# A change to a kernel

A Trainium2 kernel in Tile. Each change is traced through the code before it is run; then its result is given, and at the end why.

## The inputs

From the reference program:

~~~python
D_MODEL = 1024
BATCH = 1
SEQ = 512
DEPTH = 1
CHUNK = 64
PLE_DIM = 256
EPS = 1e-6
D_SGU = 1024
SGU_BLOCK = 128
SGU_HEADS = 8
SGU_HEAD_DIM = D_SGU // SGU_HEADS
D_CONV = 1024
CONV_WIDTH = 31
D_POOL = 1024
POOL_WINDOWS = (2, 4, 8, 16)
POOL_GROUPS = len(POOL_WINDOWS)
POOL_GROUP_DIM = D_POOL // POOL_GROUPS
N_BRANCH = 3
D_IN = 2 * D_SGU + 2 * D_CONV + D_POOL + N_BRANCH * D_MODEL
SPLITS = (2 * D_SGU, 2 * D_SGU + 2 * D_CONV, 2 * D_SGU + 2 * D_CONV + D_POOL)
D_FF = -(-8 * D_MODEL // (3 * 256)) * 256
kernel_name = "hybrid_sgu_conformer_pool_block"
_drawn_inputs = setup_inputs
def setup_inputs(seed: int = 0) -> dict:
    key = jax.random.key(seed)
    ks = jax.random.split(key, 32)
    f32 = jnp.float32
    def nrm(k, shape, scale):
        return jax.random.normal(k, shape, f32) * scale
    def gain(k, shape):
        return 1.0 + 0.05 * jax.random.normal(k, shape, f32)
    L = DEPTH
    return {
        "x": nrm(ks[0], (BATCH, SEQ, D_MODEL), 1.0),
        "p": nrm(ks[1], (DEPTH, BATCH, SEQ, PLE_DIM), 1.0),
        "g_mix_pre": gain(ks[2], (L, D_MODEL)),
        "w_in": nrm(ks[3], (L, D_MODEL, D_IN), D_MODEL ** -0.5),
        "w_sgu_s": nrm(ks[4], (L, SGU_HEADS, SGU_BLOCK, SGU_BLOCK), SGU_BLOCK ** -0.5),
        "b_sgu_s": 1.0 + 0.1 * jax.random.normal(ks[5], (L, SGU_HEADS, SGU_BLOCK), f32),
        "g_sgu_v": gain(ks[6], (L, D_SGU)),
        "b_sgu_v": nrm(ks[7], (L, D_SGU), 0.02),
        "w_sgu_out": nrm(ks[8], (L, D_SGU, D_MODEL), D_SGU ** -0.5),
        "w_dw": nrm(ks[9], (L, CONV_WIDTH, 1, D_CONV), CONV_WIDTH ** -0.5),
        "b_dw": nrm(ks[10], (L, D_CONV), 0.02),
        "g_conv_ln": gain(ks[11], (L, D_CONV)),
        "b_conv_ln": nrm(ks[12], (L, D_CONV), 0.02),
        "w_conv_out": nrm(ks[13], (L, D_CONV, D_MODEL), D_CONV ** -0.5),
        "w_pool": nrm(ks[14], (L, POOL_GROUPS, POOL_GROUP_DIM, POOL_GROUP_DIM), POOL_GROUP_DIM ** -0.5),
        "s_pool": 1.0 + 0.1 * jax.random.normal(ks[15], (L, D_POOL), f32),
        "w_pool_out": nrm(ks[16], (L, D_POOL, D_MODEL), D_POOL ** -0.5),
        "w_out": nrm(ks[17], (L, D_MODEL, D_MODEL), D_MODEL ** -0.5),
        "g_mix_post": gain(ks[18], (L, D_MODEL)),
        "g_ffn_pre": gain(ks[19], (L, D_MODEL)),
        "w_ffn_in": nrm(ks[20], (L, D_MODEL, 2 * D_FF), D_MODEL ** -0.5),
        "w_ffn_out": nrm(ks[21], (L, D_FF, D_MODEL), D_FF ** -0.5),
        "g_ffn_post": gain(ks[22], (L, D_MODEL)),
        "w_ple": nrm(ks[23], (L, PLE_DIM, D_MODEL), PLE_DIM ** -0.5),
        "w_ple_gate": nrm(ks[24], (L, D_MODEL, D_MODEL), D_MODEL ** -0.5),
    }
def setup_inputs(seed=0):
    import zlib
    import numpy as np
    out = dict(_drawn_inputs(seed))
    spreads = {}
    factors = {'g_sgu_v': 3.367, 'b_sgu_v': 8.0, 'b_dw': 3.926, 'g_conv_ln': 2.706, 'b_conv_ln': 8.0}
    for name, (base, spread) in spreads.items():
        noise = np.random.default_rng([zlib.crc32(name.encode()), seed]).standard_normal(out[name].shape)
        drawn = base * np.exp(spread * noise) if base else spread * noise
        out[name] = __import__('jax').numpy.asarray(drawn.astype(out[name].dtype))
    for name, factor in factors.items():
        out[name] = (out[name] * factor).astype(out[name].dtype)
    return out
~~~

## The kernel

This version passes the check below.

~~~python
from contextlib import ExitStack, contextmanager
import concourse.bass as bass
import concourse.tile as tile
from concourse import mybir
from concourse._compat import with_exitstack
F32 = mybir.dt.float32
F32R = mybir.dt.float32r
BF16 = mybir.dt.bfloat16
I32 = mybir.dt.int32
AF = mybir.ActivationFunctionType
ALU = mybir.AluOpType
PSUM = bass.MemoryType.PSUM
P = 128
T = 512
H = 256
D = 1024
KT = D // P
NB = T // P
Q = 32
NQ = P // Q
WIDTH = 31
DFF = 2816
FT = DFF // P
EPS = 1e-6
WINDOWS = (2, 4, 8, 16)
GROUPS = (0, 1, 2, 3)
RSQRT_SEED = 1597404670.0
RSQRT_C1, RSQRT_C2, RSQRT_S = 1.50821101, 0.50740908, 0.375 ** 0.2
HALVES = (slice(0, H), slice(H, T))
FULL = slice(0, T)
VECS = (
    "g_mix_pre", "b_dw", "g_conv_ln", "b_conv_ln", "s_pool",
    "g_mix_post", "g_ffn_pre", "g_ffn_post", "b_sgu_s",
)
N_VEC = len(VECS) * KT
N_RAW = 3
N_FIRST = 2 * N_RAW * P
N_WARM = 8
TAPS = (4, 4, 5, 2, 5)
TAPS_U = 4
X_AHEAD = (1, 2, 4, 8, 8, 8, 8, 8)
DMA_K = 5
STAT_K, STAT_A, STAT_H = 3, 14, 7
K_HALF = 3
MIX_CUT = ((0,), (1,))
MIX_SUM = (0, 1)
PLE_STAT = 2
PLE_CUT = {4: (0,), 5: (1,), 6: (2, 3, 4, 5, 6, 7)}
class InOrder:
    def __init__(self, tc):
        self.tc, self.on = tc, False
    def engine(self, engine):
        order = self
        class Engine:
            def __getattr__(self, name):
                op = getattr(engine, name)
                def call(*args, **kw):
                    inst = op(*args, **kw)
                    return order.tc.keep_in_program_order(inst) if order.on else inst
                return call
        return Engine()
    @contextmanager
    def __call__(self, on=True):
        was, self.on = self.on, on
        yield
        self.on = was
@with_exitstack
def hybrid_block(
    ctx: ExitStack,
    tc: tile.TileContext,
    xT, pT, vecs, gb_v, w_first, w_sgu, w_mix, w_pool, w_ffn_in, w_ffn_out, w_ple, w_ple_gate, out,
):
    nc = tc.nc
    order = InOrder(tc)
    dve, act_e = order.engine(nc.vector), order.engine(nc.scalar)
    pe_order = InOrder(tc)
    pe = pe_order.engine(order.engine(nc.tensor))
    dram = ctx.enter_context(tc.tile_pool(name="dram", bufs=KT, space=bass.MemoryType.DRAM))
    const = ctx.enter_context(tc.tile_pool(name="const", bufs=1))
    stream = ctx.enter_context(tc.tile_pool(name="stream", bufs=3))
    wide = ctx.enter_context(tc.tile_pool(name="wide", bufs=2))
    act = ctx.enter_context(tc.tile_pool(name="act", bufs=8))
    tmp = ctx.enter_context(tc.tile_pool(name="tmp", bufs=6))
    stat = ctx.enter_context(tc.tile_pool(name="stat", bufs=2))
    psum = ctx.enter_context(tc.tile_pool(name="psum", bufs=7, space=PSUM))
    def bank(name):
        return psum.tile([P, T], F32, tag="ps", name=name)
    def wide_tile(name):
        return wide.tile([P, KT, T], F32, tag="wide", name=name)
    def slot(tag, name, dt=F32R, shape=(2, T)):
        return act.tile([P, *shape], dt, tag=tag, name=name, bufs=6 if tag == "tm" else 8)
    def t2(name, n=T):
        return tmp.tile([P, n], F32, tag="t2", name=name)
    def row(name):
        return stat.tile([P, T], F32, tag="row", name=name)
    vec = const.tile([P, N_VEC + WIDTH * KT], F32, name="vec")
    x_all = wide_tile("x_all")
    first_all = wide.tile([P, KT * T], F32, tag="wide", name="first_all")
    first_raw = []
    def first_cuts(k):
        return ((0, 2 * P), (2 * P, N_FIRST)) if k == 0 else ((0, N_FIRST),)
    nc.scalar.dma_start(out=vec[:, :N_VEC], in_=vecs[:, :N_VEC])
    x_ahead = 0
    for k in range(KT):
        if k < 5:
            first_raw.append(first_all[:, k * N_FIRST:(k + 1) * N_FIRST])
        else:
            first_raw.append(slot("hn", "first_raw", F32, (D,))[:, :N_FIRST])
        while x_ahead < X_AHEAD[k]:
            nc.sync.dma_start(out=x_all[:, x_ahead], in_=xT[:, x_ahead])
            x_ahead += 1
        for c0, c1 in first_cuts(k):
            nc.sync.dma_start(out=first_raw[k][:, c0:c1], in_=w_first[k][:, c0:c1])
    def col(name, k):
        i = VECS.index(name) * KT + k
        return vec[:, i:i + 1]
    def tap(k, j):
        i = N_VEC + k * WIDTH + j
        return vec[:, i:i + 1]
    mean_mat = const.tile([P, P], F32R, name="mean_mat")
    dve.memset(mean_mat.bitcast(F32), 1.0 / D)
    warm = const.tile([P, 1], F32, name="warm")
    act_e.copy(warm, mean_mat.bitcast(F32)[:, :1])
    warm_up = const.tile([P, T], BF16, name="warm_up")
    dve.memset(warm_up, 0.0)
    ps = psum.tile([P, T], F32, tag="pst", name="ps_warm", bufs=1)
    for n in N_WARM * (T,) + (H,):
        pe.matmul(ps[:, :n], lhsT=warm_up[:, :P], rhs=warm_up[:, :n], start=True, stop=True)
    cnt_i = const.tile([P, WINDOWS[-1]], I32, name="cnt_i")
    nc.gpsimd.iota(cnt_i, pattern=[[1, WINDOWS[-1]]], base=1, channel_multiplier=0)
    rcnt = const.tile([P, WINDOWS[-1]], F32, name="rcnt")
    dve.tensor_copy(rcnt, cnt_i)
    dve.reciprocal(rcnt, rcnt)
    def split(hi, lo, src):
        act_e.copy(hi, src)
        dve.tensor_tensor(out=lo, in0=src, in1=hi, op=ALU.subtract)
    def split_scaled(hi, lo, src, scale):
        act_e.activation(out=hi, in_=src, func=AF.Copy, scale=scale)
        dve.scalar_tensor_tensor(out=lo, in0=src, scalar=scale, in1=hi,
                                       op0=ALU.mult, op1=ALU.subtract)
    def split_dma(hi, lo, src):
        act_e.copy(hi, src)
        act_e.activation(out=lo, in_=src, func=AF.Copy, scale=-1.0)
        nc.gpsimd.dma_start(out=lo, in_=src, accum_op=ALU.add)
    class Weights:
        AHEAD = 2
        def __init__(self):
            self.todo, self.ready, self.split = [], [], split_dma
        def add(self, src, tag=None):
            self.todo.append((src, tag))
        def _next(self):
            src, tag = self.todo.pop(0)
            n = src.shape[1]
            raw = stream.tile([P, D], F32, tag="raw", name="raw")
            nc.sync.dma_start(out=raw[:, :n], in_=src)
            if tag is None:
                hi = stream.tile([P, D], F32R, tag="hi", name="hi")
                lo = stream.tile([P, D], F32R, tag="lo", name="lo")
            else:
                hi = slot(tag, "w_hi", shape=(D,))
                lo = slot(tag, "w_lo", shape=(D,))
            self.split(hi[:, :n], lo[:, :n], raw[:, :n])
            self.ready.append((hi, lo))
        def ahead(self, n):
            while self.todo and len(self.ready) < n:
                self._next()
        def get(self, ahead=AHEAD):
            self.ahead(1)
            got = self.ready.pop(0)
            self.ahead(ahead)
            return got
    weights = Weights()
    def mm3(out, wh, wl, xh, xl, first, last):
        pe.matmul(out, lhsT=wh, rhs=xh, start=first, stop=False)
        pe.matmul(out, lhsT=wh, rhs=xl, start=False, stop=False)
        pe.matmul(out, lhsT=wl, rhs=xh, start=False, stop=last)
    def blk(w, k):
        return w[:, k * P:(k + 1) * P]
    def product(ps, w, acts, hs=FULL, k0=0, last=True, between=None):
        hi, lo = w
        for i, a in enumerate(acts):
            if between and 2 * i == len(acts):
                between()
            mm3(ps[:, hs], blk(hi, i), blk(lo, i), a[:, 0, hs], a[:, 1, hs],
                k0 + i == 0, last and i == len(acts) - 1)
    def product_k_outer(banks, blocks, acts, hs, ks=range(KT), started=False, between=None):
        done = 0
        for k in ks:
            for w, x in ((0, 0), (1, 0), (0, 1)):
                for ps, block in zip(banks, blocks):
                    if between:
                        between(done)
                    done += 1
                    pe.matmul(ps[:, hs], lhsT=blk(block[w], k), rhs=acts[k][:, x, hs],
                              start=k == w == x == 0 and not started,
                              stop=k == len(acts) - 1 and x == 1)
    background = []
    def drain(n):
        for _ in range(min(n, len(background))):
            with order():
                background.pop(0)()
    def rsqrt(y, a, t):
        dve.tensor_scalar(out=y.bitcast(I32), in0=a.bitcast(I32), scalar1=-0.5,
                          scalar2=RSQRT_SEED, op0=ALU.mult, op1=ALU.add)
        dve.tensor_tensor(out=t, in0=y, in1=y, op=ALU.mult)
        dve.scalar_tensor_tensor(out=t, in0=t, scalar=-RSQRT_C2 * RSQRT_S, in1=a,
                                 op0=ALU.mult, op1=ALU.mult)
        dve.scalar_tensor_tensor(out=y, in0=t, scalar=RSQRT_C1 * RSQRT_S, in1=y,
                                 op0=ALU.add, op1=ALU.mult)
        third_order(y, a, t)
    def table_rsqrt(y, a, t):
        table_guess(y, a)
        third_order(y, a, t)
    def table_guess(y, a):
        act_e.activation(out=y, in_=a, func=AF.Abs_reciprocal_sqrt, scale=RSQRT_S ** -2)
    def load_table(func):
        act_e.activation(out=warm, in_=mean_mat.bitcast(F32)[:, :1], func=func)
    def third_order(y, a, t):
        dve.tensor_tensor(out=t, in0=y, in1=y, op=ALU.mult)
        dve.tensor_tensor(out=t, in0=t, in1=a, op=ALU.mult)
        dve.scalar_tensor_tensor(out=t, in0=t, scalar=-10.0 / 3.0 * RSQRT_S ** 2, in1=t,
                                 op0=ALU.add, op1=ALU.mult)
        dve.scalar_tensor_tensor(out=y, in0=t, scalar=5.0 * RSQRT_S ** 4, in1=y,
                                 op0=ALU.add, op1=ALU.mult)
    def channel_mean(sums, halves=None):
        ps = psum.tile([P, T], F32, tag="pst", name="ps_stat", bufs=1)
        ps = ps[:, :sums.shape[1]]
        if halves is None:
            pe.matmul(ps, lhsT=mean_mat.bitcast(F32), rhs=sums, start=True, stop=True)
        else:
            for i, half in enumerate(halves):
                pe.matmul(ps, lhsT=mean_mat, rhs=half, start=i == 0, stop=i == 1)
        return ps
    def split_sums(sums):
        halves = [tmp.tile([P, T], F32R, tag="t2", name="sum_half") for _ in range(2)]
        split(*halves, sums)
        return halves
    def inv_rms(sums, y, halves=None, rsqrt=rsqrt):
        rsqrt(y, channel_mean(sums, halves), t2("rs_t", sums.shape[1]))
    def square(src, name="sq"):
        sq = t2(name, src.shape[1])
        act_e.activation(out=sq, in_=src, func=AF.Square)
        return sq
    def add_square(sums, src, i, engine):
        if i == 0:
            act_e.activation(out=sums, in_=src, func=AF.Square)
        else:
            add_sq(sums, square(src), i, engine)
    def add_sq(sums, sq, i, engine):
        if i == 1:
            dve.scalar_tensor_tensor(out=sums, in0=sq, scalar=EPS * D / P, in1=sums,
                                     op0=ALU.add, op1=ALU.add)
        else:
            engine.tensor_tensor(out=sums, in0=sums, in1=sq, op=ALU.add)
    C_U, C_V, C_A, C_G, C_P, C_M = 0, 8, 16, 24, 32, 40
    S_SGU, S_CONV, S_POOL, S_OUT = 64, 72, 80, 88
    N_HALF = 2
    N_PAIR = 3
    def add_mix(*blocks):
        for b in blocks:
            weights.add(w_mix[b])
    for k in range(N_RAW, KT):
        add_mix(C_A + k, C_G + k)
    add_mix(*range(C_V, C_V + 8))
    weights.add(w_sgu, "tm")
    add_mix(*range(C_U, C_U + 8))
    SGU_LAG = 6
    for n in range(KT + SGU_LAG):
        if n < KT:
            add_mix(C_M + n)
        if n >= SGU_LAG:
            add_mix(S_SGU + n - SGU_LAG)
    for g in GROUPS:
        add_mix(C_P + 2 * g, C_P + 2 * g + 1)
        if 0 < g < GROUPS[-1]:
            weights.add(w_pool[g - 1])
    POOL_LAG = 3
    for n in range(KT + POOL_LAG):
        if n < KT:
            add_mix(C_M + 16 + n)
        if n == 0:
            weights.add(w_pool[GROUPS[-2]])
        if n == POOL_LAG:
            weights.add(w_pool[GROUPS[-1]])
        if n >= POOL_LAG:
            add_mix(S_POOL + n - POOL_LAG)
    add_mix(*range(C_M + 8, C_M + 16))
    add_mix(*range(S_CONV, S_CONV + KT))
    for n in range(KT):
        weights.add(w_mix[S_OUT + n], "tm" if KT - N_HALF <= n < KT - 1 else None)
    for b in range(2 * FT):
        weights.add(w_ffn_in[b], "br" if b < 4 else "tm" if 6 <= b < 9 else None)
    ffn_out_cuts = ((0, 8), (8, 15), (15, 22))
    N_LAST = 3
    def add_out(n, c):
        c0, c1 = ffn_out_cuts[c]
        weights.add(w_ffn_out[n][:, c0 * P:c1 * P])
    for n in range(KT - 2):
        for c in range(3):
            add_out(n, c)
    for n, c in ((KT - 2, 0), (KT - 1, 0), (KT - 2, 1), (KT - 2, 2)):
        add_out(n, c)
    weights.add(pT, "hn")
    weights.add(w_ple[0], "hn")
    add_out(KT - 1, 1)
    add_out(KT - 1, 2)
    weights.add(w_ple[1], "hn")
    for n in range(KT):
        weights.add(w_ple_gate[n], "hn" if n == 0 else None)
    xg = [slot("br", f"xg{k}") for k in range(KT)]
    x_sums = row("x_sums")
    first = []
    for k in range(KT):
        if k < 7:
            pair = [slot("cv" if k < 4 else "tm", "first", shape=(D,)) for _ in range(2)]
        else:
            pair = [stream.tile([P, D], F32R, tag=t, name=t) for t in ("hi", "lo")]
        first.append([w[:, :N_FIRST] for w in pair])
    def x_high(k):
        act_e.activation(out=xg[k][:, 0], in_=x_all[:, k], func=AF.Copy, scale=col("g_mix_pre", k))
    def x_low(k):
        dve.scalar_tensor_tensor(out=xg[k][:, 1], in0=x_all[:, k], scalar=col("g_mix_pre", k),
                                 in1=xg[k][:, 0], op0=ALU.mult, op1=ALU.subtract)
    def w_split(k):
        for c0, c1 in first_cuts(k):
            hi, lo = (w[:, c0:c1] for w in first[k])
            (split_dma if k >= DMA_K else split)(hi, lo, first_raw[k][:, c0:c1])
    def x_square(k):
        add_square(x_sums, x_all[:, k], k, dve)
    h_conv = [slot("cv", f"h_conv{i}", F32) for i in range(4)]
    acc = [slot("cv", f"acc{i}", F32) for i in range(4)]
    def h_of(k):
        return h_conv[k // 2][:, k % 2, :]
    def acc_of(k):
        return acc[k // 2][:, k % 2, :]
    def conv_first(k):
        dve.tensor_scalar(out=acc_of(k), in0=h_of(k), scalar1=tap(k, WIDTH - 1),
                                    scalar2=col("b_dw", k), op0=ALU.mult, op1=ALU.add)
    def conv_tap(k, s):
        dve.scalar_tensor_tensor(
            out=acc_of(k)[:, s:], in0=h_of(k)[:, :T - s], scalar=tap(k, WIDTH - 1 - s),
            in1=acc_of(k)[:, s:], op0=ALU.mult, op1=ALU.add)
    def conv_add(k):
        if k == 1:
            nc.gpsimd.tensor_tensor(out=conv_sum, in0=acc_of(0), in1=acc_of(1), op=ALU.add)
        elif k > 1:
            nc.gpsimd.tensor_tensor(out=conv_sum, in0=conv_sum, in1=acc_of(k), op=ALU.add)
    def queue_conv(k):
        background.append(lambda: conv_first(k))
        for s in range(1, WIDTH):
            background.append(lambda s=s: conv_tap(k, s))
        background.append(lambda: conv_add(k))
    def glu(k, ps_a, ps_g, scale=None):
        sig = t2("sig")
        src = ps_g
        if scale is not None:
            dve.tensor_tensor(out=sig, in0=ps_g, in1=scale, op=ALU.mult)
            src = sig
        act_e.activation(out=sig, in_=src, func=AF.Sigmoid)
        if scale is not None:
            dve.tensor_tensor(out=sig, in0=sig, in1=scale, op=ALU.mult)
        dve.tensor_tensor(out=h_of(k), in0=ps_a, in1=sig, op=ALU.mult)
        queue_conv(k)
    hn = [slot("hn", f"hn{k}") for k in range(KT)]
    x_inv = row("x_inv")
    conv_sum = row("conv_sum")
    banks = [bank("ps_first") for _ in range(2 * N_RAW)]
    def first_product(k, passes, js=range(2 * N_RAW)):
        for w, a in passes:
            for j in js:
                pe.matmul(banks[j], lhsT=blk(first[k][w], j), rhs=xg[k][:, a],
                          start=k == 0 and w == a == 0, stop=k == KT - 1 and w == 1)
    passes = ((0, 0), (0, 1), (1, 0))
    with order():
        (c0, c1), cut = first_cuts(0)
        hi, lo = (w[:, c0:c1] for w in first[0])
        dve.tensor_copy(hi, first_raw[0][:, c0:c1])
        x_high(0)
        dve.tensor_tensor(out=lo, in0=first_raw[0][:, c0:c1], in1=hi, op=ALU.subtract)
        x_low(0)
        hi, lo = (w[:, slice(*cut)] for w in first[0])
        split(hi, lo, first_raw[0][:, slice(*cut)])
        first_product(0, passes, range(c1 // P))
        first_product(0, passes, range(c1 // P, 2 * N_RAW))
        x_square(0)
        x_high(1)
        w_split(1)
        x_low(1)
        x_square(1)
        x_square(2)
        first_product(1, passes)
        x_high(2)
        w_split(2)
        x_low(2)
        for k in range(3, 6):
            x_square(k)
        first_product(2, passes)
        x_high(3)
        w_split(3)
        for k in range(6, KT):
            x_square(k)
        x_low(3)
        for k in (4, 5):
            x_high(k)
            w_split(k)
            if k == 4:
                x_halves = split_sums(x_sums)
            x_low(k)
        first_product(3, passes[:2])
        ps_x = channel_mean(x_sums, x_halves)
        first_product(3, passes[2:])
        for k in range(4, KT):
            if k >= 6:
                x_high(k)
                w_split(k)
        weights.ahead(2)
        weights.split = split
        rsqrt(x_inv, ps_x, t2("rs_t"))
        x_low(6)
        x_low(7)
        low = None
        for i in range(KT):
            t = t2("nrm")
            dve.scalar_tensor_tensor(out=t, in0=x_all[:, i], scalar=col("g_mix_pre", i),
                                     in1=x_inv, op0=ALU.mult, op1=ALU.mult)
            act_e.copy(hn[i][:, 0], t)
            if low:
                low()
            low = lambda i=i, t=t: dve.tensor_tensor(out=hn[i][:, 1], in0=t, in1=hn[i][:, 0],
                                                     op=ALU.subtract)
        low()
        for k in range(4, KT):
            first_product(k, passes)
    nc.sync.dma_start(out=vec[:, N_VEC:], in_=vecs[:, N_VEC:])
    for k in range(N_RAW):
        glu(k, banks[2 * k], banks[2 * k + 1], x_inv)
    for k in range(N_RAW, KT):
        pair = []
        for _ in range(2):
            ps = bank("ps_ag")
            w = weights.get()
            with order():
                product(ps, w, hn)
            pair.append(ps)
            drain(TAPS[0])
        glu(k, *pair)
    def natural(dst, evacuate, taps):
        for c in range(2):
            banks = [bank("ps_nat") for _ in range(NB)]
            for kk in range(4):
                hi, lo = weights.get()
                for b in range(NB):
                    if b == NB // 2:
                        yield c, kk, 0
                    ts = slice(b * P, (b + 1) * P)
                    for j in range(2):
                        k = 2 * kk + j
                        a = hn[k]
                        ws = slice(j * T, (j + 1) * T)
                        pe.matmul(banks[b], lhsT=a[:, 0, ts], rhs=hi[:, ws],
                                         start=k == 0, stop=False)
                        pe.matmul(banks[b], lhsT=a[:, 1, ts], rhs=hi[:, ws],
                                         start=False, stop=False)
                        pe.matmul(banks[b], lhsT=a[:, 0, ts], rhs=lo[:, ws],
                                         start=False, stop=k == KT - 1)
                drain(taps)
                if kk == 3:
                    for b in range(NB):
                        evacuate(dst, b, c, banks[b])
                yield c, kk, 1
    def blocks_of(t):
        return t.rearrange("p a b -> p (a b)").rearrange("p (g n a) -> p n g a", n=NB, a=Q)
    def of_head(t, h):
        return t[:, h]
    def grouped(t):
        return t.rearrange("p (g a) -> p g a", a=Q)
    v_tile = wide_tile("v_all")
    v_all = blocks_of(v_tile)
    v_stats = const.tile([P, NB, 2, 6], F32, name="v_stats")
    def v_gelu(dst, b, c, ps):
        v = dst[:, b, c * T // Q:(c + 1) * T // Q]
        act_e.activation(out=v, in_=grouped(ps), func=AF.Gelu_apprx_tanh)
        dve.bn_stats(out=v_stats[:, b, c, :], in_=v)
    g_bc = slot("tm", "g_bc", F32, (D,))
    nc.sync.dma_start(out=g_bc, in_=gb_v[0:1, :].broadcast_to([P, D]))
    b_bc = slot("tm", "b_bc", F32, (D,))
    nc.sync.dma_start(out=b_bc, in_=gb_v[1:2, :].broadcast_to([P, D]))
    for _ in natural(v_all, v_gelu, TAPS[1]):
        pass
    mv = const.tile([P, NB, 2], F32, name="v_mv")
    for b in range(NB):
        dve.bn_aggr(out=mv[:, b, :], in_=v_stats[:, b])
    v_a = const.tile([P, NB], F32, name="v_a")
    v_y = const.tile([P, NB], F32, name="v_y")
    v_t = const.tile([P, NB], F32, name="v_t")
    dve.tensor_scalar(out=v_a, in0=mv[:, :, 1], scalar1=EPS, scalar2=None, op0=ALU.add)
    rsqrt(v_y, v_a, v_t)
    def v_norm(b):
        dve.tensor_scalar(out=v_all[:, b], in0=v_all[:, b], scalar1=mv[:, b, 0:1],
                                scalar2=v_y[:, b:b + 1], op0=ALU.subtract, op1=ALU.mult)
    def v_gain(b):
        dve.tensor_tensor(out=v_all[:, b], in0=v_all[:, b], in1=grouped(g_bc), op=ALU.mult)
        nc.gpsimd.tensor_tensor(out=v_all[:, b], in0=v_all[:, b], in1=grouped(b_bc), op=ALU.add)
    background[:0] = [lambda f=f, b=b: f(b) for b in range(NB) for f in (v_norm, v_gain)]
    sg_hi, sg_lo = weights.get()
    for w in (sg_hi, sg_lo):
        masked = w.rearrange("p (h i) -> p h i", h=KT)
        dve.memset(masked[64:128, :, 0:64].bitcast(F32), 0.0)
    u_tile = wide_tile("u_all")
    u_all = blocks_of(u_tile)
    def u_gelu(dst, b, c, ps):
        act_e.activation(out=dst[:, b, c * T // Q:(c + 1) * T // Q], in_=grouped(ps),
                         func=AF.Gelu_apprx_tanh)
    sgu_T = [None] * KT
    def mix_head(h):
        cs = slice(h * P, (h + 1) * P)
        vs = slot("tm", "v_split")
        split(vs[:, 0], vs[:, 1], of_head(v_tile, h))
        ps = bank("ps_mix")
        mm3(ps, sg_hi[:, cs], sg_lo[:, cs], vs[:, 0], vs[:, 1], True, True)
        gated, corners = t2("gated"), t2("corners")
        sgu_T[h] = slot("br", f"sgu{h}")
        with order():
            dve.scalar_tensor_tensor(out=gated, in0=ps, scalar=col("b_sgu_s", h),
                                     in1=of_head(u_tile, h), op0=ALU.add, op1=ALU.mult)
            dve.transpose(out=corners, in_=gated)
        home = dram.tile([P, T], F32, name="home")
        for i in range(NQ):
            nc.sync.dma_start(
                out=home[:, i * P:(i + 1) * P].rearrange("(q a) f -> a q f", q=NQ),
                in_=corners[i * Q:(i + 1) * Q].rearrange("a (q f) -> a q f", q=NQ))
        nc.sync.dma_start(out=sgu_T[h][:, 1].bitcast(F32), in_=home)
    def split_head(h):
        hi, lo = sgu_T[h][:, 0], sgu_T[h][:, 1]
        with order():
            act_e.copy(hi, lo.bitcast(F32))
        dve.tensor_tensor(out=lo, in0=lo.bitcast(F32), in1=hi, op=ALU.subtract)
    heads = {(1, 0): ((), (0,)), (1, 1): ((), (1,)), (2, 1): ((), (2,)),
             (3, 0): ((0,), ()), (3, 1): ((1,), (3,))}
    for c, kk, behind in natural(u_all, u_gelu, 0):
        pe_order.on = c == 1 or kk == 3
        done, mixed = heads.get((kk, behind), ((), ())) if c == 1 else ((), ())
        for h in done:
            split_head(h)
        for h in mixed:
            mix_head(h)
        if behind:
            drain(TAPS_U)
    pe_order.on = False
    merged = wide_tile("merged")
    def gate_tile(dst, taps, between=None):
        ps = bank("ps_gate")
        w = weights.get()
        half = KT // 2 if between else KT
        product(ps, w, hn[:half], last=not between)
        if between:
            between()
            product(ps, [h[:, half * P:] for h in w], hn[half:], k0=half)
        act_e.activation(out=dst, in_=ps, func=AF.Sigmoid)
        drain(taps)
    def branch_tile(acts, taps):
        ps = bank("ps_br")
        product(ps, weights.get(), acts)
        drain(taps)
        return ps
    for n in range(KT + SGU_LAG):
        if n < KT:
            gate_tile(merged[:, n, :], TAPS[2])
        if n < SGU_LAG:
            for h in ((), (2,), (3,), (4,), (5, 6), (7,))[n]:
                split_head(h)
            for h in ((4,), (5, 6), (7,), (), (), ())[n]:
                mix_head(h)
        else:
            i = n - SGU_LAG
            ps = branch_tile(sgu_T, TAPS[2])
            gate = merged[:, i, :].rearrange("p (n i b) -> p i n b", n=NB, i=NQ)
            dve.tensor_tensor(out=gate, in0=ps.rearrange("p (i n b) -> p i n b", n=NB, i=NQ),
                              in1=gate, op=ALU.mult)
    z_all = wide_tile("z_all")
    pool_T = [None] * KT
    pooled = [None] * 4
    def pool_windows(gi):
        w = WINDOWS[gi]
        z = z_all[:, 2 * gi:2 * gi + 2, :]
        cur, d = z, 1
        while d < w:
            nxt = slot("tm", "win", F32)
            nc.gpsimd.tensor_tensor(out=nxt[:, :, d:], in0=cur[:, :, d:], in1=cur[:, :, :T - d], op=ALU.add)
            nc.gpsimd.tensor_copy(nxt[:, :, :d], cur[:, :, :d])
            cur, d = nxt, 2 * d
        head = rcnt[:, None, :w].broadcast_to([P, 2, w])
        dve.tensor_tensor(out=cur[:, :, :w], in0=cur[:, :, :w], in1=head, op=ALU.mult)
        dve.tensor_tensor(out=cur[:, :, :w], in0=cur[:, :, :w], in1=z[:, :, :w], op=ALU.subtract)
        dve.scalar_tensor_tensor(out=cur[:, :, w:], in0=cur[:, :, w:], scalar=1.0 / w,
                                       in1=z[:, :, w:], op0=ALU.mult, op1=ALU.subtract)
        hi = slot("tm", "pl_hi")
        lo = slot("tm", "pl_lo")
        split(hi, lo, cur)
        pooled[gi] = hi, lo
    def pool_map(gi):
        wh, wl = weights.get()
        hi, lo = pooled[gi]
        for j in range(2):
            n = 2 * gi + j
            ps = bank("ps_pool")
            for k in range(2):
                s = slice(k * 256 + j * P, k * 256 + (j + 1) * P)
                mm3(ps, wh[:, s], wl[:, s], hi[:, k], lo[:, k], k == 0, k == 1)
            pool_T[n] = slot("br", f"pool{n}")
            split_scaled(pool_T[n][:, 0], pool_T[n][:, 1], ps, col("s_pool", n))
    for g in GROUPS:
        for n in (2 * g, 2 * g + 1):
            ps = bank("ps_z")
            product(ps, weights.get(), hn)
            act_e.copy(z_all[:, n, :], ps)
            drain(TAPS[3])
        pool_windows(g)
        if 0 < g < GROUPS[-1]:
            pool_map(g - 1)
    gates = []
    maps = {0: lambda: pool_map(GROUPS[-2]), POOL_LAG: lambda: pool_map(GROUPS[-1])}
    for n in range(KT + POOL_LAG):
        if n < KT:
            gates.append(t2("gate"))
            gate_tile(gates[n], TAPS[4], maps.get(n))
        if n == KT + POOL_LAG - 1:
            drain(len(background))
            conv_halves = split_sums(conv_sum)
        if n >= POOL_LAG:
            i = n - POOL_LAG
            ps = branch_tile(pool_T, TAPS[4])
            t = t2("br")
            dve.tensor_tensor(out=t, in0=ps, in1=gates[i], op=ALU.mult)
            nc.gpsimd.tensor_tensor(out=merged[:, i, :], in0=merged[:, i, :], in1=t, op=ALU.add)
    ps_mu = channel_mean(conv_sum, conv_halves)
    var_sum = row("var_sum")
    conv_inv = row("conv_inv")
    conv_T = [slot("br", f"conv{k}") for k in range(KT)]
    def ln_center(k):
        dve.tensor_tensor(out=acc_of(k), in0=acc_of(k), in1=ps_mu, op=ALU.subtract)
        add_square(var_sum, acc_of(k), k, dve)
    def ln_out(k):
        a = acc_of(k)
        dve.tensor_tensor(out=a, in0=a, in1=conv_inv, op=ALU.mult)
        act_e.activation(out=a, in_=a, func=AF.Silu, scale=col("g_conv_ln", k), bias=col("b_conv_ln", k))
        split(conv_T[k][:, 0], conv_T[k][:, 1], a)
    for k in range(KT):
        ln_center(k)
    inv_rms(var_sum, conv_inv, split_sums(var_sum))
    for k in range(KT):
        ln_out(k)
    gate_b = wide_tile("gate_b")
    for n in range(KT):
        gate_tile(gate_b[:, n, :], 0)
    mix_T = [slot("hn", f"mix{k}") for k in range(KT)]
    for n in range(KT):
        ps = branch_tile(conv_T, 0)
        t = t2("br")
        dve.tensor_tensor(out=t, in0=ps, in1=gate_b[:, n, :], op=ALU.mult)
        dve.tensor_tensor(out=t, in0=t, in1=merged[:, n, :], op=ALU.add)
        split(mix_T[n][:, 0], mix_T[n][:, 1], t)
    o_all = wide_tile("o_all")
    h_all = wide_tile("h_all")
    for k in range(0, KT, 2):
        nc.sync.dma_start(out=h_all[:, k:k + 2], in_=xT[:, k:k + 2])
    class Residual:
        def __init__(self, o, hs, y, dst, scale):
            self.o, self.hs, self.y, self.dst, self.scale = o, hs, y, dst, scale
            self.low = None
        def tile(self, k, hs=None):
            hs = hs or self.hs
            d, s, h = self.dst[k], self.scale(k), h_all[:, k, hs]
            t = self.o[:, k, hs]
            dve.tensor_tensor(out=t, in0=t, in1=self.y[:, hs], op=ALU.mult)
            self.flush()
            dve.tensor_tensor(out=h, in0=h, in1=t, op=ALU.add)
            act_e.activation(out=d[:, 0, hs], in_=h, func=AF.Copy, scale=s)
            self.low = lambda: dve.scalar_tensor_tensor(
                out=d[:, 1, hs], in0=h, scalar=s, in1=d[:, 0, hs], op0=ALU.mult, op1=ALU.subtract)
        def flush(self):
            if self.low:
                self.low()
            self.low = None
    hg = [slot("cv", f"hg{k}") for k in range(KT)]
    o_sums = row("o_sums")
    h_sums = row("h_sums")
    h_inv = row("h_inv")
    def mix_tile(n, w, hs, between=None):
        ps = bank("ps_o")
        product(ps, w, mix_T, hs, between=between)
        sq = None
        if n == 0:
            act_e.activation(out=o_sums[:, hs], in_=ps[:, hs], func=AF.Square)
        else:
            sq = square(ps[:, hs], "o_sq")
        act_e.activation(out=o_all[:, n, hs], in_=ps[:, hs], func=AF.Copy, scale=col("g_mix_post", n))
        return sq
    def add_mixed(sq, n, hs):
        if n:
            add_sq(o_sums[:, hs], sq, n, dve)
    def ffn_gain(k):
        return col("g_ffn_pre", k)
    def square_h(k, hs):
        sq = o_all[:, k, hs] if k else h_sums[:, hs]
        act_e.activation(out=sq, in_=h_all[:, k, hs], func=AF.Square)
    def add_h(k, hs):
        if k:
            add_sq(h_sums[:, hs], o_all[:, k, hs], k, dve)
    lo_half, hi_half = HALVES
    with order():
        load_table(AF.Abs_reciprocal_sqrt)
        for n in range(KT - N_HALF):
            sq = mix_tile(n, weights.get(2), FULL)
            add_mixed(sq, n, FULL)
            weights.ahead((3, 4, 6, 7, 8, 8)[n])
        late = [weights.get(0) for _ in range(N_HALF)]
        blocks = [weights.get(0) for _ in range(2 * N_PAIR)]
        for i in range(N_HALF):
            n = KT - N_HALF + i
            add_mixed(mix_tile(n, late[i], lo_half), n, lo_half)
        o_inv = t2("o_inv")
        res = Residual(o_all, lo_half, o_inv, hg, ffn_gain)
        sqs = []
        def add_next():
            if sqs:
                add_mixed(*sqs.pop(0), hi_half)
        for i in range(N_HALF):
            n = KT - N_HALF + i
            mean = (lambda: inv_rms(o_sums[:, lo_half], o_inv[:, lo_half],
                                    rsqrt=table_rsqrt)) if i == 0 else None
            sqs.append((mix_tile(n, late[i], hi_half, mean), n))
            for k in MIX_CUT[i]:
                res.tile(k)
                if k in MIX_SUM:
                    add_next()
        banks = [bank("ps_f") for _ in range(2 * N_PAIR)]
        def mean_ahead(done):
            if done == STAT_A:
                ps_o, y, t = channel_mean(o_sums[:, hi_half]), o_inv[:, hi_half], t2("rs_t", H)
                table_guess(y, ps_o)
                res.tile(K_HALF - 1)
                third_order(y, ps_o, t)
        product_k_outer(banks, blocks, hg, lo_half, range(1), between=mean_ahead)
        for k in range(K_HALF):
            res.tile(k, hi_half)
        for k in range(K_HALF, KT):
            res.tile(k, FULL)
            square_h(k - K_HALF, FULL)
            if k > K_HALF:
                add_h(k - K_HALF - 1, FULL)
        res.flush()
        for k in range(KT - K_HALF, KT):
            square_h(k, FULL)
        for k in range(KT - K_HALF - 1, KT):
            add_h(k, FULL)
        h_halves = split_sums(h_sums)
        weights.ahead(2)
        product_k_outer(banks, blocks, hg, lo_half, range(1, K_HALF))
        product_k_outer(banks, blocks, hg, hi_half, range(K_HALF), started=True)
        product_k_outer(banks, blocks, hg, FULL, range(K_HALF, STAT_H))
        inv_rms(h_sums, h_inv, h_halves)
        product_k_outer(banks, blocks, hg, FULL, range(STAT_H, KT))
    f_T = []
    def swiglu(ps_g, ps_u):
        i = len(f_T)
        g = t2("silu")
        dve.tensor_tensor(out=g, in0=ps_g, in1=h_inv, op=ALU.mult)
        act_e.activation(out=g, in_=g, func=AF.Silu)
        f = t2("f")
        dve.tensor_tensor(out=f, in0=ps_u, in1=h_inv, op=ALU.mult)
        dve.tensor_tensor(out=f, in0=f, in1=g, op=ALU.mult)
        d = slot("hn" if i < 8 else "br" if i < 16 else "tm", f"f{i}")
        f_T.append(d)
        split(d[:, 0], d[:, 1], f)
    def ffn_tile(ahead=2):
        ps = bank("ps_f")
        product(ps, weights.get(ahead), hg)
        return ps
    with order():
        pair = [ffn_tile(0)]
        swiglu(banks[0], banks[1])
        pair.append(ffn_tile(1))
        swiglu(banks[2], banks[3])
        weights.ahead(2)
        swiglu(banks[4], banks[5])
        swiglu(*pair)
    for i in range(N_PAIR + 1, FT):
        swiglu(ffn_tile(), ffn_tile())
    o2_all = wide_tile("o2_all")
    h2 = [slot("cv", f"h2_{k}") for k in range(KT)]
    f_sums = row("f_sums")
    def evacuate(ps, n):
        add_square(f_sums, ps, n, dve)
        act_e.activation(out=o2_all[:, n], in_=ps, func=AF.Copy, scale=col("g_ffn_post", n))
    def ffn_out(ps, n, c, w):
        c0, c1 = ffn_out_cuts[c]
        product(ps, w, f_T[c0:c1], FULL, c0, c1 == FT)
    for n in range(KT - 2):
        ps = bank("ps_fo")
        for c in range(3):
            ffn_out(ps, n, c, weights.get())
        evacuate(ps, n)
    ple = [slot("br", f"ple{i}", F32) for i in range(4)]
    def ple_product(n, w, p, hs=FULL, between=None):
        ps = bank("ps_ple")
        for k in range(2):
            s = slice((2 * (n % 4) + k) * P, (2 * (n % 4) + k + 1) * P)
            ts = slice(k * T + hs.start, k * T + hs.stop)
            for i, (a, b) in enumerate(((0, 0), (0, 1), (1, 0))):
                pe.matmul(ps[:, hs], lhsT=w[a][:, s], rhs=p[b][:, ts],
                          start=k == i == 0, stop=k == 1 and i == 2)
                if between and i == 2:
                    between()
                    between = None
        return ps
    def gate_of(ps, hs):
        g = t2("pg", hs.stop - hs.start)
        act_e.activation(out=g, in_=ps[:, hs], func=AF.Sigmoid)
        return g
    def finish(g, n, hs, embedded):
        dve.tensor_tensor(out=g, in0=g, in1=embedded[:, hs], op=ALU.mult)
        dve.tensor_tensor(out=g, in0=g, in1=h_all[:, n, hs], op=ALU.add)
        nc.sync.dma_start(out=out[:, n, hs], in_=g)
    with order():
        load_table(AF.Abs_reciprocal_sqrt)
        ps, ps_last = bank("ps_fo"), bank("ps_fo")
        ffn_out(ps, KT - 2, 0, weights.get(2))
        ffn_out(ps_last, KT - 1, 0, weights.get(1))
        w = weights.get(1)
        ffn_out(ps, KT - 2, 1, w)
        weights.ahead(3)
        w = weights.get(2)
        ffn_out(ps, KT - 2, 2, w)
        p_w, w_ple_0 = weights.get(0), weights.get(0)
        weights.ahead(3)
        evacuate(ps, KT - 2)
        last = [weights.get(0), weights.get(0)]
        weights.ahead(3)
        ffn_out(ps_last, KT - 1, 1, last[0])
        weights.ahead(4)
        ffn_out(ps_last, KT - 1, 2, last[1])
        evacuate(ps_last, KT - 1)
        f_halves = split_sums(f_sums)
        w_ple_1 = weights.get(0)
        blocks = [weights.get(0) for _ in range(N_LAST)]
        f_inv = t2("f_inv")
        res = Residual(o2_all, FULL, f_inv, h2, lambda k: 1.0)
        for n in range(KT - 1):
            ps = ple_product(n, w_ple_1 if n >= 4 else w_ple_0, p_w, FULL,
                             (lambda: inv_rms(f_sums, f_inv, f_halves, table_rsqrt))
                             if n == PLE_STAT else None)
            act_e.copy(ple[n // 2][:, n % 2], ps)
            for k in PLE_CUT.get(n, ()):
                res.tile(k)
        res.flush()
        banks = [bank("ps_pg") for _ in range(N_LAST)]
        product_k_outer(banks, blocks, h2, FULL)
        weights.ahead(2)
        for n in range(N_LAST):
            finish(gate_of(banks[n], FULL), n, FULL, ple[n // 2][:, n % 2])
        for n in range(N_LAST, KT - 1):
            ps = bank("ps_pg")
            product(ps, weights.get(), h2)
            finish(gate_of(ps, FULL), n, FULL, ple[n // 2][:, n % 2])
        ps = bank("ps_pg")
        product(ps, weights.get(), h2)
        gates = [gate_of(ps, hs) for hs in HALVES]
        for g, hs in zip(gates, HALVES):
            finish(g, KT - 1, hs, ple_product(KT - 1, w_ple_1, p_w, hs))
def _blocks(w):
    k, n = w.shape
    return w.reshape(k // P, P, n // P, P).transpose(2, 1, 0, 3).reshape(n // P, P, k)
def _wide_blocks(w):
    return w.reshape(4, 2, P, 2, T).transpose(3, 0, 2, 1, 4).reshape(8, P, D)
def _arrays(x, p, g_mix_pre, w_in, w_sgu_s, b_sgu_s, g_sgu_v, b_sgu_v, w_sgu_out, w_dw, b_dw,
            g_conv_ln, b_conv_ln, w_conv_out, w_pool, s_pool, w_pool_out, w_out, g_mix_post,
            g_ffn_pre, w_ffn_in, w_ffn_out, g_ffn_post, w_ple, w_ple_gate):
    import numpy as np
    def per_channel(a):
        return a.reshape(KT, P).T
    named = {
        "g_mix_pre": g_mix_pre, "b_dw": b_dw, "g_conv_ln": g_conv_ln, "b_conv_ln": b_conv_ln,
        "s_pool": s_pool, "g_mix_post": g_mix_post, "g_ffn_pre": g_ffn_pre,
        "g_ffn_post": g_ffn_post, "b_sgu_s": b_sgu_s,
    }
    taps = w_dw[0, :, 0, :].reshape(WIDTH, KT, P).transpose(2, 1, 0).reshape(P, KT * WIDTH)
    w_in = w_in[0]
    both = w_ffn_in[0].reshape(D, 2, FT, P).transpose(0, 2, 1, 3).reshape(D, 2 * DFF)
    return {
        "xT": x[0].T.reshape(KT, P, T).transpose(1, 0, 2),
        "pT": p[0, 0].T.reshape(2, P, T).transpose(1, 0, 2).reshape(P, 2 * T),
        "vecs": np.concatenate([per_channel(named[n][0]) for n in VECS] + [taps], axis=1),
        "gb_v": np.concatenate([g_sgu_v, b_sgu_v], axis=0),
        "w_first": w_in[:, 2 * D:4 * D].reshape(KT, P, 2, KT, P)[:, :, :, :N_RAW]
        .transpose(0, 1, 3, 2, 4).reshape(KT, P, N_FIRST),
        "w_sgu": w_sgu_s[0].transpose(2, 0, 1).reshape(P, D),
        "w_mix": np.concatenate(
            [_wide_blocks(w_in[:, :D]), _wide_blocks(w_in[:, D:2 * D]), _blocks(w_in[:, 2 * D:])]
            + [_blocks(w[0]) for w in (w_sgu_out, w_conv_out, w_pool_out, w_out)], axis=0),
        "w_pool": w_pool[0].reshape(4, 2, P, 256).transpose(0, 2, 1, 3).reshape(4, P, 512),
        "w_ffn_in": _blocks(both),
        "w_ffn_out": _blocks(w_ffn_out[0]),
        "w_ple": w_ple[0].reshape(2, P, 2, 4, P).transpose(2, 1, 3, 0, 4).reshape(2, P, D),
        "w_ple_gate": _blocks(w_ple_gate[0]),
    }
def kernel(**inputs):
    import numpy as np
    import concourse.bacc as bacc
    from concourse.bass_utils import run_bass_kernel_spmd
    nc = bacc.Bacc("TRN2", target_bir_lowering=False, num_devices=1)
    arrays, args = {}, {}
    for name, a in _arrays(**inputs).items():
        a = np.ascontiguousarray(a)
        arrays[f"in_{name}"] = a
        args[name] = nc.dram_tensor(f"in_{name}", a.shape, mybir.dt.from_np(a.dtype), kind="ExternalInput").ap()
    args["out"] = nc.dram_tensor("out_dram", (P, KT, T), F32, kind="ExternalOutput").ap()
    with tile.TileContext(nc, schedule_with_timeline_sim=True) as tc:
        hybrid_block(tc, **args)
    r = run_bass_kernel_spmd(nc, [arrays], core_ids=[0])
    got = np.asarray(r.results[0]["out_dram"])
    return np.ascontiguousarray(got.transpose(1, 0, 2).reshape(D, T).T).reshape(1, T, D)
~~~

## The check

Each version is built for the chip and then run in the instruction-level simulator with its race detector on. The run must end, and the outputs must be finite and agree with the reference within bounds. A version can fail by a data race, a semaphore race, a deadlock, NaN or inf, wrong values, a read of memory that it has not written, or a refusal by the build. The simulator fills memory that was never written with NaN and refuses most reads of bytes that still belong to an earlier tile. Tile gives a tile its slot at its first write; tiles of one tag take their slots in the order in which the code first writes them, while other ready work may be reordered; a deadlock over slots is found when the kernel is built.

## Change 1, to the kernel above

~~~diff
--- before.py
+++ after.py
@@ -40,7 +40,7 @@
 TAPS_U = 4
 X_AHEAD = (1, 2, 4, 8, 8, 8, 8, 8)
 DMA_K = 5
-STAT_K, STAT_A, STAT_H = 3, 14, 7
+STAT_K, STAT_A, STAT_H = 3, 22, 7
 K_HALF = 3
 MIX_CUT = ((0,), (1,))
 MIX_SUM = (0, 1)
@@ -232,7 +232,12 @@
                 pe.matmul(ps, lhsT=mean_mat, rhs=half, start=i == 0, stop=i == 1)
         return ps
     def split_sums(sums):
-        halves = [tmp.tile([P, T], F32R, tag="t2", name="sum_half") for _ in range(2)]
+        n = sums.shape[1]
+        if n == T:
+            halves = [tmp.tile([P, T], F32R, tag="t2", name="sum_half") for _ in range(2)]
+        else:
+            both = tmp.tile([P, 2, n], F32R, tag="t2", name="sum_half")
+            halves = [both[:, i] for i in range(2)]
         split(*halves, sums)
         return halves
     def inv_rms(sums, y, halves=None, rsqrt=rsqrt):
@@ -721,7 +726,7 @@
             add_mixed(mix_tile(n, late[i], lo_half), n, lo_half)
         o_inv = t2("o_inv")
         res = Residual(o_all, lo_half, o_inv, hg, ffn_gain)
-        sqs = []
+        sqs, hi_halves = [], []
         def add_next():
             if sqs:
                 add_mixed(*sqs.pop(0), hi_half)
@@ -734,14 +739,16 @@
                 res.tile(k)
                 if k in MIX_SUM:
                     add_next()
+                    if not sqs and i:
+                        hi_halves += split_sums(o_sums[:, hi_half])
         banks = [bank("ps_f") for _ in range(2 * N_PAIR)]
         def mean_ahead(done):
             if done == STAT_A:
-                ps_o, y, t = channel_mean(o_sums[:, hi_half]), o_inv[:, hi_half], t2("rs_t", H)
+                ps_o, y, t = channel_mean(o_sums[:, hi_half], hi_halves), o_inv[:, hi_half], t2("rs_t", H)
                 table_guess(y, ps_o)
                 res.tile(K_HALF - 1)
                 third_order(y, ps_o, t)
-        product_k_outer(banks, blocks, hg, lo_half, range(1), between=mean_ahead)
+        product_k_outer(banks, blocks, hg, lo_half, range(K_HALF - 1), between=mean_ahead)
         for k in range(K_HALF):
             res.tile(k, hi_half)
         for k in range(K_HALF, KT):
@@ -756,7 +763,7 @@
             add_h(k, FULL)
         h_halves = split_sums(h_sums)
         weights.ahead(2)
-        product_k_outer(banks, blocks, hg, lo_half, range(1, K_HALF))
+        product_k_outer(banks, blocks, hg, lo_half, range(K_HALF - 1, K_HALF))
         product_k_outer(banks, blocks, hg, hi_half, range(K_HALF), started=True)
         product_k_outer(banks, blocks, hg, FULL, range(K_HALF, STAT_H))
         inv_rms(h_sums, h_inv, h_halves)
~~~

### Trace

1. Hunks, in order.
 - `STAT_A` goes from 14 to 22. It is the `done` value at which `mean_ahead` acts.
 - `split_sums` takes `n = sums.shape[1]`. For n below T it makes one `[P, 2, n]` F32R tile under tag "t2" and returns two slices.
 - A list `hi_halves` is created beside `sqs`.
 - Inside the cut loop, `hi_halves += split_sums(o_sums[:, hi_half])` runs under a condition.
 - `mean_ahead` passes `hi_halves` to `channel_mean` (tag "pst", one bank).
 - The first `product_k_outer` covers `range(K_HALF - 1)` = k 0, 1, and the later one covers k 2 only.

2. `STAT_A`: is 22 ever reached? `banks` has 6 entries, so each k gives 3 × 6 = 18 calls. Two k values give `done` 0 to 35. At 22, k = 1 (18 to 35) and pass (0,0) (18 to 23). `mean_ahead` therefore fires once, before the fifth bank of that pass. With the old `range(1)` 22 would be missed, but the change lengthens the loop.

3. `split_sums`, full width: callers with `x_sums`, `conv_sum`, `var_sum`, `h_sums` and `f_sums` have n = 512 and take the old branch. For n = 256 the tile is 2 × 256 × 4 = 2048 bytes per partition, equal to the `[P, 512]` slot. `both[:, 0]` and `both[:, 1]` are `[P, 256]`, the shape of `o_sums[:, 256:512]`. `split` writes the first by ScalarE copy and the second by VectorE subtract, all in SBUF, so the operands are legal. Both slices are fully written before any matmul that reads them in the code.

4. When is `hi_halves` filled, and could it be empty or hold four entries?
 - i = 0: `sqs` receives (sq, 6); `MIX_CUT[0]` is (0,); `res.tile(0)`; 0 is in `MIX_SUM`, so `add_next()` pops it. `sqs` is empty, but i is 0, so nothing is split.
 - i = 1: `sqs` receives (sq, 7); k = 1; `res.tile(1)`; `add_next()` pops it; `not sqs and i` holds, and one split occurs.
 The list holds exactly two slices. The sums in the high half are complete by then: n 0 to 5 were added FULL, and 6 and 7 by `add_next`. The split follows those adds in the code and depends on them through `o_sums`, which Tile tracks.

5. `channel_mean(o_sums[:, hi_half], hi_halves)`: `ps[:, :256]`, two matmuls with `mean_mat` (F32R) against F32R halves, start on i = 0 and stop on i = 1. Two passes add hi and lo, so the sum is at least as exact as the split supplies. The accumulation group sits in the "pst" bank, which is not one of the seven "ps" banks. The Trainium skill's PSUM page says a `first_mm` matmul clears the bits of the 2 KiB bank that it writes; the open `ps_f` groups are in other banks, so interrupting them in mid-pass costs nothing.

6. "pst" has one buffer. The earlier user is the low-half mean, read by `table_guess` on ScalarE and by `third_order` on VectorE (`in1=a`). Both precede the new matmuls in the code, and neither waits on them. The next user is the `h_sums` mean, after all reads of `ps_o`. The single slot turns over.

7. The k = 1 products now run earlier. Does the low part of `hg[1]` exist when it is read? `Residual.tile` defers it: `self.low = lambda: ...`, run by `flush` in a later tile. After the cut loop, `res.tile(1)` has written `hg[1][:, 0, lo]`, and its low part is still pending. The pass (0,1), the only one reading `acts[k][:, x, hs]` with x = 1, covers `done` 30 to 35. At `done` 22 `mean_ahead` calls `res.tile(K_HALF - 1)`, that is `res.tile(2)`, whose `self.flush()` emits the pending write. It is therefore emitted before the first read at 30. The low part of `hg[0]` was flushed by `res.tile(1)`, before pass (0,1) of k = 0 at 12 to 17.

8. `hg[2]`: its low part is pending after `mean_ahead`; `res.tile(0, hi_half)` flushes it. The shortened `range(2, 3)` product comes after that. The lambda keeps its own `d`, `s`, `h`, `hs`, so the later call cannot change its target.

9. Coverage: low half k 0, 1, then 2; high half k 0 to 2 with `started=True`; FULL 3 to 6; FULL 7. Every k is used once per half. The start flag is set only at k = w = x = 0 of the first call. That clears the whole bank's bits, so the first high-half matmul, without start, overwrites columns 256 to 511, as the PSUM page describes for disjoint columns. Moving low-half k = 1 earlier touches only columns 0 to 255.

10. Can in-order queues form a cycle? TensorE at `done` 22 waits on the split: ScalarE copy, then VectorE subtract. Ahead of that copy on ScalarE is the `hg[1]` high write; ahead of the subtract on VectorE are `res.tile(1)` and the add. These need the low-half mean and the n = 7 squares, both earlier on TensorE. At 30 TensorE needs the low write of `hg[1]`, which on VectorE follows the subtract and the multiply of `res.tile(2)` by the low half of `o_inv`. The high-half `third_order` is behind it. ScalarE's `table_guess` needs only the mean at 22. Each wait points backwards.

11. Slots of "t2" (6): from `o_inv` the first writes are `o_inv`, `rs_t`, the n = 6 square, the n = 7 square, `both`, `rs_t` of width H, then two `h_halves`. Six fit exactly. If the first `h_halves` tile had to take `o_inv`'s slot, would that hang? The last reader of `o_inv` is `res.tile(7, FULL)`, earlier in the code than `split_sums(h_sums)`, and nothing before the split waits on the split. The second can take `rs_t`'s slot or an older one. `both` is released by the mean at 22, which precedes its successors in the code.

12. Weights: the six `blocks` were taken before the loop, and `blk(block[w], 1)` lies within 1024 columns. `weights.ahead(2)` still sits before the k = 2 product, and loads blocks under "tm" that the change does not touch.

13. Forecast: a pass. The riskiest new access is the read of `hg[1][:, 1]` at `done` 30, closed by `self.flush()` inside `res.tile(K_HALF - 1)` at `done` 22. Next is the `hi_halves` tile in a six-slot tag, where every wait was found to point to earlier work. No fault stands.

Verdict before the run: it passes the check (chance of passing: 94 in 100).

### Result

The version passed the check.

## Why change 1 passed

A near version read memory that it had not written, or went out of bounds:

~~~text
RuntimeError: Attempt to read data for sbuf tensor o_inv_4193 (id: 533) accessed memory that's potentially conflicting with
  - o_sq_3996 (line 93, id: 503)
~~~

From that version to this one:

~~~diff
--- before.py
+++ after.py
@@ -41,5 +41,5 @@
 X_AHEAD = (1, 2, 4, 8, 8, 8, 8, 8)
 DMA_K = 5
-STAT_K, STAT_A, STAT_H = 3, 18, 7
+STAT_K, STAT_A, STAT_H = 3, 22, 7
 K_HALF = 3
 MIX_CUT = ((0,), (1,))
@@ -749,5 +749,5 @@
                 res.tile(K_HALF - 1)
                 third_order(y, ps_o, t)
-        product_k_outer(banks, blocks, hg, lo_half, range(1), between=mean_ahead)
+        product_k_outer(banks, blocks, hg, lo_half, range(K_HALF - 1), between=mean_ahead)
         for k in range(K_HALF):
             res.tile(k, hi_half)
@@ -764,5 +764,5 @@
         h_halves = split_sums(h_sums)
         weights.ahead(2)
-        product_k_outer(banks, blocks, hg, lo_half, range(1, K_HALF))
+        product_k_outer(banks, blocks, hg, lo_half, range(K_HALF - 1, K_HALF))
         product_k_outer(banks, blocks, hg, hi_half, range(K_HALF), started=True)
         product_k_outer(banks, blocks, hg, FULL, range(K_HALF, STAT_H))
~~~

`mean_ahead` acts only on `if done == STAT_A`, and it holds the only code that writes `o_inv[:, hi_half]`. The loop therefore has to reach that count.

With six banks and three passes, each k of `product_k_outer` makes 18 calls. Now `range(K_HALF - 1)` gives two k values, so `done` runs from 0 to 35. The value 22 comes once, in the first pass of k = 1. There `table_guess` and `third_order` write the high half, before `res.tile(k, hi_half)` multiplies by `self.y[:, hs]`. The kernel before the change was safe in the same way: 14 lies within 0 to 17.

The near version set `STAT_A` to 18 but kept `range(1)`. Its counts end at 17, so the callback never fired. Its message names a read of `o_inv` over bytes still belonging to `o_sq`, an earlier tile of the same "t2" tag. The instruction is not printed; it is likely the multiply in `res.tile(0, hi_half)`.

The rule comes from the code's equality test and from the check, which refuses such a read. The later `range(K_HALF - 1, K_HALF)` keeps each k used once.

On a chip. No chip run of this version is shown, and a pass in the simulator leaves that open.

The trace in hindsight. The forecast was right. Step 2 decided it: 18 calls per k, 36 in all, 22 reached once, and missed with `range(1)`. It did not follow the miss to the unwritten half of `o_inv`, which is what the near run shows, and the last step ranked the low part of `hg[1]` above it. That read is also closed: the flush is issued at 22, the first use at 30. Step 10 has one false detail: it puts the n = 7 squares on TensorE, but `square` issues them on ScalarE; the products that they read are earlier on TensorE, so its conclusion stands. The pass settles, for the build and simulator, the doubts over the six "t2" slots and over queue order in steps 10 and 11.

To carry over. When a callback fires on an exact count inside a loop, recount the loop's calls whenever the count or the range changes, and check which later reads depend on what the callback alone writes.
